# Prompt attention: the last query block's meta-token scores computed once for all heads, and a new order of value and turn work on the tensor engine

A Trainium2 kernel in raw Bass, reviewed for correctness before it was run.

## The reference

~~~python
import jax, jax.numpy as jnp
from jax import lax
import numpy as np
D_MODEL = 1024
BATCH = 1
SEQ = 1024
DEPTH = 1
DEC_BATCH = 8
DEC_SEQ = 4
PAST_LEN = 2048
PAGE_SIZE = 128
N_META = 16
RET_HEADS = 4
RET_DK = 128
RET_DV = 128
RET_CHUNK = 128
MLA_HEADS = 4
Q_LORA = 384
KV_LORA = 256
QK_NOPE = 128
QK_ROPE = 64
V_DIM = 128
D_FF = 2816
CONV_W = 3
ATTN_BLOCK = 128
ROPE_THETA = 10000.0
EPS = 1e-6
RET_W = RET_HEADS * RET_DV
MLA_W = MLA_HEADS * V_DIM
MIX_W = RET_W + MLA_W
SOFTMAX_SCALE = (QK_NOPE + QK_ROPE) ** -0.5
IN_WIDTHS = (RET_HEADS * RET_DK, RET_HEADS * RET_DK, RET_W, RET_W, Q_LORA, KV_LORA, QK_ROPE)
IN_W = sum(IN_WIDTHS)
IN_SPLITS = tuple(int(s) for s in np.cumsum(IN_WIDTHS)[:-1])
kernel_name = 'hybrid_retention_mla_convffn_step'
def rmsnorm(x, g):
    xf = x.astype(jnp.float32)
    y = xf * lax.rsqrt(jnp.mean(xf * xf, axis=-1, keepdims=True) + EPS)
    return (y * g.astype(jnp.float32)).astype(x.dtype)
def rope(x, pos):
    d = x.shape[-1]
    inv = ROPE_THETA ** (-jnp.arange(0, d, 2, dtype=jnp.float32) / d)
    ang = pos.astype(jnp.float32)[:, None] * inv[None, :]
    cos = jnp.cos(ang)[:, None, :]
    sin = jnp.sin(ang)[:, None, :]
    xf = x.astype(jnp.float32)
    x1, x2 = xf[..., : d // 2], xf[..., d // 2:]
    return jnp.concatenate([x1 * cos - x2 * sin, x1 * sin + x2 * cos], axis=-1).astype(x.dtype)
def retention_log_decay():
    return jnp.log1p(-jnp.exp2(-5.0 - jnp.arange(RET_HEADS, dtype=jnp.float32)))
def mixer_inputs(h, pos, w_in, g_q, w_uq, g_kv, w_uk):
    B, T, _ = h.shape
    z = h @ w_in
    q_r, k_r, v_r, g_r, c_q, c_kv, k_pe = jnp.split(z, IN_SPLITS, axis=-1)
    q_r = rope(q_r.reshape(B, T, RET_HEADS, RET_DK), pos)
    k_r = rope(k_r.reshape(B, T, RET_HEADS, RET_DK), pos) * (RET_DK ** -0.5)
    v_r = v_r.reshape(B, T, RET_HEADS, RET_DV)
    q = (rmsnorm(c_q, g_q) @ w_uq).reshape(B, T, MLA_HEADS, QK_NOPE + QK_ROPE)
    q_pe = rope(q[..., QK_NOPE:], pos)
    q_lat = jnp.einsum('bthn,chn->bthc', q[..., :QK_NOPE], w_uk)
    c_kv = rmsnorm(c_kv, g_kv)
    k_pe = rope(k_pe[:, :, None, :], pos)[:, :, 0, :]
    return q_r, k_r, v_r, g_r, q_lat, q_pe, c_kv, k_pe
def retention_chunk(state, q, k, v, log_gamma):
    L = q.shape[1]
    n = jnp.arange(L, dtype=jnp.float32)
    diff = n[:, None] - n[None, :]
    decay = jnp.where(diff >= 0, jnp.exp(log_gamma[:, None, None] * jnp.maximum(diff, 0.0)), 0.0)
    qf, kf, vf = q.astype(jnp.float32), k.astype(jnp.float32), v.astype(jnp.float32)
    scores = jnp.einsum('blhd,bmhd->bhlm', qf, kf) * decay[None]
    inner = jnp.einsum('bhlm,bmhe->blhe', scores, vf)
    q_dec = qf * jnp.exp((n + 1.0)[:, None] * log_gamma[None, :])[None, :, :, None]
    cross = jnp.einsum('blhd,bhde->blhe', q_dec, state)
    k_dec = kf * jnp.exp((L - 1.0 - n)[:, None] * log_gamma[None, :])[None, :, :, None]
    new_state = jnp.exp(L * log_gamma)[None, :, None, None] * state + jnp.einsum('blhd,blhe->bhde', k_dec, vf)
    return new_state, inner + cross
def retention_prompt(q, k, v, log_gamma):
    B, T = q.shape[0], q.shape[1]
    state0 = jnp.zeros((B, RET_HEADS, RET_DK, RET_DV), jnp.float32)
    state, o_meta = retention_chunk(state0, q[:, :N_META], k[:, :N_META], v[:, :N_META], log_gamma)
    nc = (T - N_META) // RET_CHUNK
    def to_chunks(a):
        return a[:, N_META:].reshape(B, nc, RET_CHUNK, a.shape[2], a.shape[3]).swapaxes(0, 1)
    def step(s, xs):
        return retention_chunk(s, xs[0], xs[1], xs[2], log_gamma)
    state, o = lax.scan(step, state, (to_chunks(q), to_chunks(k), to_chunks(v)))
    o = o.swapaxes(0, 1).reshape(B, nc * RET_CHUNK, RET_HEADS, RET_DV)
    return jnp.concatenate([o_meta, o], axis=1), state
def mla_attend(q_lat, q_pe, segments):
    qf = q_lat.astype(jnp.float32)
    pf = q_pe.astype(jnp.float32)
    scores = []
    for c_kv, k_pe, mask in segments:
        s = (jnp.einsum('bqhc,bkc->bhqk', qf, c_kv.astype(jnp.float32))
             + jnp.einsum('bqhr,bkr->bhqk', pf, k_pe.astype(jnp.float32))) * SOFTMAX_SCALE
        scores.append(jnp.where(mask, s, -jnp.inf))
    p = jax.nn.softmax(jnp.concatenate(scores, axis=-1), axis=-1)
    out = 0.0
    start = 0
    for c_kv, _, _ in segments:
        n = c_kv.shape[1]
        out = out + jnp.einsum('bhqk,bkc->bqhc', p[..., start:start + n], c_kv.astype(jnp.float32))
        start += n
    return out
def mla_prompt(q_lat, q_pe, c_kv, k_pe):
    B, T = q_lat.shape[0], q_lat.shape[1]
    mpos = jnp.arange(N_META)
    out_meta = mla_attend(q_lat[:, :N_META], q_pe[:, :N_META],
                          ((c_kv[:, :N_META], k_pe[:, :N_META], mpos[None, :] <= mpos[:, None]),))
    nb = (T - N_META) // ATTN_BLOCK
    kpos = jnp.arange(T)
    qb = q_lat[:, N_META:].reshape(B, nb, ATTN_BLOCK, MLA_HEADS, KV_LORA).swapaxes(0, 1)
    pb = q_pe[:, N_META:].reshape(B, nb, ATTN_BLOCK, MLA_HEADS, QK_ROPE).swapaxes(0, 1)
    starts = N_META + jnp.arange(nb) * ATTN_BLOCK
    def block(args):
        ql, qp, s0 = args
        qpos = s0 + jnp.arange(ATTN_BLOCK)
        return mla_attend(ql, qp, ((c_kv, k_pe, kpos[None, :] <= qpos[:, None]),))
    out = lax.map(block, (qb, pb, starts))
    out = out.swapaxes(0, 1).reshape(B, nb * ATTN_BLOCK, MLA_HEADS, KV_LORA)
    return jnp.concatenate([out_meta, out], axis=1)
def mixer_output(o_r, g_r, o_lat, w_uv, w_out):
    B, T = g_r.shape[0], g_r.shape[1]
    of = o_r.astype(jnp.float32)
    of = of * lax.rsqrt(jnp.mean(of * of, axis=-1, keepdims=True) + EPS)
    ret = of.reshape(B, T, RET_W) * jax.nn.silu(g_r.astype(jnp.float32))
    mla = jnp.einsum('bthc,chv->bthv', o_lat, w_uv.astype(jnp.float32)).reshape(B, T, MLA_W)
    return jnp.concatenate([ret, mla], axis=-1).astype(w_out.dtype) @ w_out
def conv_ffn(h, buf, w_up, conv_w, conv_b, w_down):
    u = h @ w_up
    T = u.shape[1]
    up = jnp.concatenate([buf.astype(u.dtype), u], axis=1)
    c = conv_b
    for j in range(CONV_W):
        c = c + conv_w[j] * up[:, j:j + T]
    a, g = jnp.split(c, 2, axis=-1)
    y = (jax.nn.silu(g) * a) @ w_down
    return y, up[:, up.shape[1] - (CONV_W - 1):]
def setup_inputs(seed: int = 0) -> dict:
    key = jax.random.key(seed)
    ks = jax.random.split(key, 24)
    n_pages = PAST_LEN // PAGE_SIZE
    n_used = DEC_BATCH * n_pages
    n_pool = n_used + n_used // 4
    def nrm(k, shape, scale=1.0):
        return jax.random.normal(k, shape, jnp.float32) * scale
    page_table = jax.random.permutation(ks[6], n_pool)[:n_used].reshape(DEC_BATCH, n_pages).astype(jnp.int32)
    return {
        'x_prompt': nrm(ks[0], (BATCH, SEQ, D_MODEL)),
        'x_sample': nrm(ks[1], (DEC_BATCH, DEC_SEQ, D_MODEL)),
        'cache_kv_latent': nrm(ks[2], (DEPTH, n_pool, PAGE_SIZE, KV_LORA)),
        'cache_k_rope': nrm(ks[3], (DEPTH, n_pool, PAGE_SIZE, QK_ROPE)),
        'state_retention': nrm(ks[4], (DEPTH, DEC_BATCH, RET_HEADS, RET_DK, RET_DV), 0.3),
        'state_ffn_conv': nrm(ks[5], (DEPTH, DEC_BATCH, CONV_W - 1, 2 * D_FF)),
        'page_table': page_table,
        'meta_tokens': nrm(ks[7], (N_META, D_MODEL)),
        'g_mix': 1.0 + nrm(ks[8], (DEPTH, D_MODEL), 0.01),
        'w_in': nrm(ks[9], (DEPTH, D_MODEL, IN_W), D_MODEL ** -0.5),
        'g_q': 1.0 + nrm(ks[10], (DEPTH, Q_LORA), 0.01),
        'w_uq': nrm(ks[11], (DEPTH, Q_LORA, MLA_HEADS * (QK_NOPE + QK_ROPE)), Q_LORA ** -0.5),
        'g_kv': 1.0 + nrm(ks[12], (DEPTH, KV_LORA), 0.01),
        'w_uk': nrm(ks[13], (DEPTH, KV_LORA, MLA_HEADS, QK_NOPE), KV_LORA ** -0.5),
        'w_uv': nrm(ks[14], (DEPTH, KV_LORA, MLA_HEADS, V_DIM), KV_LORA ** -0.5),
        'w_out': nrm(ks[15], (DEPTH, MIX_W, D_MODEL), MIX_W ** -0.5),
        'g_ffn': 1.0 + nrm(ks[16], (DEPTH, D_MODEL), 0.01),
        'w_up': nrm(ks[17], (DEPTH, D_MODEL, 2 * D_FF), D_MODEL ** -0.5),
        'conv_w': nrm(ks[18], (DEPTH, CONV_W, 2 * D_FF), CONV_W ** -0.5),
        'conv_b': nrm(ks[19], (DEPTH, 2 * D_FF), 0.01),
        'w_down': nrm(ks[20], (DEPTH, D_FF, D_MODEL), D_FF ** -0.5),
        'g_final': 1.0 + nrm(ks[21], (D_MODEL,), 0.01),
    }
def reference(x_prompt, x_sample, cache_kv_latent, cache_k_rope, state_retention, state_ffn_conv,
              page_table, meta_tokens, g_mix, w_in, g_q, w_uq, g_kv, w_uk, w_uv, w_out,
              g_ffn, w_up, conv_w, conv_b, w_down, g_final):
    B = x_prompt.shape[0]
    hp = jnp.concatenate([jnp.broadcast_to(meta_tokens.astype(x_prompt.dtype)[None], (B, N_META, D_MODEL)),
                          x_prompt], axis=1)
    Tp = hp.shape[1]
    pos_p = jnp.arange(Tp)
    hs = x_sample
    DB, Ls = hs.shape[0], hs.shape[1]
    past_len = page_table.shape[1] * PAGE_SIZE
    pos_s = past_len + jnp.arange(Ls)
    log_gamma = retention_log_decay()
    past_mask = jnp.ones((Ls, past_len), dtype=bool)
    self_mask = jnp.tril(jnp.ones((Ls, Ls), dtype=bool))
    kv_p, pe_p, ret_p, conv_p = [], [], [], []
    kv_s, pe_s, ret_s, conv_s = [], [], [], []
    for l in range(DEPTH):
        a = rmsnorm(hp, g_mix[l])
        q_r, k_r, v_r, g_r, q_lat, q_pe, c_kv, k_pe = mixer_inputs(a, pos_p, w_in[l], g_q[l], w_uq[l], g_kv[l], w_uk[l])
        o_r, st = retention_prompt(q_r, k_r, v_r, log_gamma)
        o_lat = mla_prompt(q_lat, q_pe, c_kv, k_pe)
        hp = hp + mixer_output(o_r, g_r, o_lat, w_uv[l], w_out[l])
        f, buf = conv_ffn(rmsnorm(hp, g_ffn[l]), jnp.zeros((B, CONV_W - 1, 2 * D_FF), hp.dtype),
                          w_up[l], conv_w[l], conv_b[l], w_down[l])
        hp = hp + f
        kv_p.append(c_kv)
        pe_p.append(k_pe)
        ret_p.append(st.astype(state_retention.dtype))
        conv_p.append(buf.astype(state_ffn_conv.dtype))
        a = rmsnorm(hs, g_mix[l])
        q_r, k_r, v_r, g_r, q_lat, q_pe, c_kv, k_pe = mixer_inputs(a, pos_s, w_in[l], g_q[l], w_uq[l], g_kv[l], w_uk[l])
        st, o_r = retention_chunk(state_retention[l].astype(jnp.float32), q_r, k_r, v_r, log_gamma)
        past_kv = cache_kv_latent[l][page_table].reshape(DB, past_len, KV_LORA)
        past_pe = cache_k_rope[l][page_table].reshape(DB, past_len, QK_ROPE)
        o_lat = mla_attend(q_lat, q_pe, ((past_kv, past_pe, past_mask), (c_kv, k_pe, self_mask)))
        hs = hs + mixer_output(o_r, g_r, o_lat, w_uv[l], w_out[l])
        f, buf = conv_ffn(rmsnorm(hs, g_ffn[l]), state_ffn_conv[l], w_up[l], conv_w[l], conv_b[l], w_down[l])
        hs = hs + f
        kv_s.append(c_kv)
        pe_s.append(k_pe)
        ret_s.append(st.astype(state_retention.dtype))
        conv_s.append(buf.astype(state_ffn_conv.dtype))
    y_prompt = rmsnorm(hp[:, N_META:], g_final)
    y_sample = rmsnorm(hs, g_final)
    return (y_prompt, y_sample,
            jnp.stack(kv_p), jnp.stack(pe_p), jnp.stack(ret_p), jnp.stack(conv_p),
            jnp.stack(kv_s), jnp.stack(pe_s), jnp.stack(ret_s), jnp.stack(conv_s))
_drawn_inputs = setup_inputs
def setup_inputs(seed=0):
    import zlib
    import numpy as np
    out = dict(_drawn_inputs(seed))
    spreads = {}
    factors = {'cache_k_rope': 4.216,
     'g_mix': 3.979,
     'g_q': 8.0,
     'g_kv': 5.921,
     'g_ffn': 5.739,
     'conv_b': 8.0,
     'g_final': 5.492}
    for name, (base, spread) in spreads.items():
        noise = np.random.default_rng([zlib.crc32(name.encode()), seed]).standard_normal(out[name].shape)
        drawn = base * np.exp(spread * noise) if base else spread * noise
        out[name] = __import__('jax').numpy.asarray(drawn.astype(out[name].dtype))
    for name, factor in factors.items():
        out[name] = (out[name] * factor).astype(out[name].dtype)
    return out
~~~

## The kernel before

This version passed the check below.

Parts that the change does not touch are left out, as marked.

~~~python
from contextlib import ExitStack, contextmanager
import numpy as np
import concourse.bass as bass
from concourse import mybir
F32 = mybir.dt.float32
F32R = mybir.dt.float32r
I32 = mybir.dt.int32
ALU = mybir.AluOpType
ACT = mybir.ActivationFunctionType
AX_X = mybir.AxisListType.X
P = 128
D = 1024
KD = D // P
DEC_B, DEC_T, META, SEQ = 8, 4, 16, 1024
NS = DEC_B * DEC_T
T0 = NS + META
TOK = T0 + SEQ
PROMPT0 = NS
TP = META + SEQ
NT = 1 + SEQ // P
H, DK = 4, 128
QL, KVL, RO = 384, 256, 64
QK = DK + RO
F = 2816
NF = F // P
PAST, PAGE = 2048, 128
NPAGE = PAST // PAGE
EPS = 1e-6
SCALE = float(QK) ** -0.5
GAMMA = [1.0 - 2.0 ** (-5 - h) for h in range(H)]
SCRATCH = {}
MASKED = -1.0e30
COLS = [(0, 358), (358, 358), (716, 356)]
def col0(j):
    return 0 if j == 0 else T0 + P * (j - 1)
def rows(j):
    return T0 if j == 0 else P
class Kit:
# ... lines 39 to 42 left out
    def sb(self, ctx, name, shape, dt=F32):
        return ctx.enter_context(self.nc.sbuf_tensor("s_" + name, list(shape), dt))
    def ps(self, ctx, name, banks):
        return ctx.enter_context(self.nc.psum_tensor("p_" + name, [P, banks, 512], F32))
    def sem(self, name):
        if self.phase_sems is None:
            return self.whole.enter_context(self.nc.semaphore(name))
        handle = self.nc.alloc_semaphore(name=name)
# ... lines 51 to 53 left out
    def phase(self):
# ... lines 55 to 69 left out
        for h in sems:
            self.nc.release_semaphore(h)
# ... lines 72 to 75 left out
def store_rows(eng, j, sample_dst, prompt_dst, src, sem):
    n = 0
    if j == 0:
        eng.dma_start(sample_dst[0:NS, :], src[0:NS]).then_inc(sem, 16)
        eng.dma_start(prompt_dst[0:META, :], src[NS:T0]).then_inc(sem, 16)
        n = 2
    else:
# ... lines 83 to 149 left out
GROUPS = [("kv", 2432, 320), ("cq", 2048, 384), ("q", 0, 512), ("k", 512, 512), ("v", 1024, 512), ("g", 1536, 512)]
def input_projection(kit, x, t, load_x, ident, xh, xl, gkv_row, gq_row, spill, outs):
    nc = kit.nc
    with ExitStack() as c:
# ... lines 154 to 199 left out
        NG = len(GROUPS)
# ... lines 201 to 398 left out
def retention(kit, t, spill, state_in, state_out_p, state_out_s, ident, mh, ml):
    nc = kit.nc
    NZ = 4
    with ExitStack() as c:
# ... lines 403 to 426 left out
        S = {n: kit.sem("rt_" + n) for n in (
# ... lines 428 to 434 left out
        with nc.Block() as block:
# ... lines 436 to 505 left out
            def _(dve):
                dve.wait_ge(S["tables"], 32)
                def k_part(j):
                    dve.wait_ge(S["turned"], 2 * j + 2)
                    if j >= 2:
                        dve.wait_ge(S["scored"], j - 1)
                    n = rows(j)
                    dve.tensor_copy(kf[:, j % 2, :, 0:n], heads(turn_b[:, 1, :])[:, :, 0:n]).then_inc(S["k_out"], 1)
                def keep_part(j):
                    n = rows(j)
                    dve.wait_ge(S["scored"], j + 1)
                    if j >= 2:
                        dve.wait_ge(S["out_done"], j - 1)
                    dve.tensor_tensor(pt[0:n, j % 2, :, 0:n], heads(score_b[0:n, 0, :])[:, :, 0:n],
                                      keep[0:n, min(j, 1), :, 0:n], ALU.mult).then_inc(S["kept"], 1)
                def state_part(j):
                    dve.wait_ge(S["state_done"], j + 1)
# ... lines 523 to 532 left out
                def gate_part(j):
# ... lines 534 to 539 left out
                    dve.tensor_tensor(og[0:n, j % 2], heads(out_b[0:n, j % 2, :]),
                                      rs[0:n, j, :].unsqueeze(2).to_broadcast([n, H, DK]), ALU.mult
                                      ).then_inc(S["scaled"], 1)
                    dve.wait_ge(S["scaled"], j + 1)
                    dve.tensor_tensor(og[0:n, j % 2], og[0:n, j % 2], heads(zt[0:n, j % NZ, 3, :]), ALU.mult
                                      ).then_inc(S["gated"], 1)
# ... lines 546 to 581 left out
            def _(pe):
# ... lines 583 to 603 left out
                for j in range(NT):
# ... lines 605 to 609 left out
                    for h in range(H):
                        m = pe.matmul(score_b[0:n, 0, h * P:h * P + n], kf[:, j % 2, h, 0:n], qf[:, j % 2, h, 0:n],
                                      start=True, stop=True)
                    m.then_inc(S["scored"], 1)
                    if j + 1 < NT:
                        turn(j + 1)
# ... lines 616 to 624 left out
                    if j >= 2:
                        pe.wait_ge(S["scaled"], j - 1)
                    if j == 0:
                        pe.wait_ge(S["q_own"], 1)
# ... lines 629 to 653 left out
def latent_projections(kit, t, spill, x, ident, w_uv, w_uk, kn, vt, qn, qp, kp):
    nc = kit.nc
    NZ = 4
    with ExitStack() as c:
# ... lines 658 to 667 left out
        S = {n: kit.sem("lp_" + n) for n in (
# ... lines 669 to 673 left out
        with nc.Block() as block:
# ... lines 675 to 694 left out
            def _(act):
                def turn_out(j):
                    n, c0 = rows(j), col0(j)
                    act.wait_ge(S["turned"], 2 * j + 1)
                    act.activation(zf[:, 0:4, c0:c0 + n], turn_b[:, 0, :].rearrange("p (k d) -> p k d", k=4)[:, :, 0:n],
                                   ACT.Copy).then_inc(S["turn_a"], 1)
                turn_out(0)
                for i, (kind, a, cols) in enumerate(items):
                    if i + 1 < NT:
                        turn_out(i + 1)
# ... lines 705 to 708 left out
                    else:
                        to = (kn if kind == "k" else qn)[:, a, cols[0]:cols[0] + cols[1]]
                        act.activation(to, proj_b[:, i % 3, 0:cols[1]], ACT.Copy).then_inc(S["proj_out"], 1)
            @block.vector
            def _(dve):
                def turn_out(j):
                    n, c0 = rows(j), col0(j)
                    dve.wait_ge(S["turned"], 2 * j + 2)
                    dve.tensor_copy(zf[:, 4, c0:c0 + n], turn_b[:, 1, 0:n])
                    dve.tensor_copy(kp[:, c0:c0 + n], turn_b[:, 1, P:P + n]).then_inc(S["turn_b"], 1)
                turn_out(0)
                dve.wait_ge(S["weights"], 64)
                def out_part(j):
                    n, c0 = rows(j), col0(j)
                    dve.wait_ge(S["rturned"], j + 1)
                    dve.tensor_copy(qp[:, :, c0:c0 + n], rturn_b[:, 0, 0:256].rearrange("p (a d) -> p a d", a=2)[:, :, 0:n]
                                    ).then_inc(S["r_out"], 1)
                for j in range(NT):
# ... lines 727 to 730 left out
                    z = rope_b[0:n, s, 0:H * RO].rearrange("p (h d) -> p h d", h=H)
                    half = RO // 2
                    if j >= 2:
                        dve.wait_ge(S["rturned"], j - 1)
                    dve.tensor_tensor(t1[0:n, s], z, rope[0:n, j, 0, :].unsqueeze(1).to_broadcast([n, H, RO]), ALU.mult)
                    for to, of in ((0, half), (half, 0)):
                        m = dve.tensor_tensor(t2[0:n, s, :, to:to + half], z[:, :, of:of + half],
                                              rope[0:n, j, 1, to:to + half].unsqueeze(1).to_broadcast([n, H, half]),
                                              ALU.mult)
                    m.then_inc(S["rotated"], 1)
# ... lines 741 to 746 left out
            def _(pe):
# ... lines 748 to 758 left out
                def rope_part(j):
                    n, c0 = rows(j), col0(j)
                    if j >= 2:
                        pe.wait_ge(S["rotated"], j - 1)
# ... lines 763 to 766 left out
                def rturn_part(j):
# ... lines 768 to 771 left out
                    for a in range(2):
                        m = pe.transpose(rturn_b[:, 0, a * P:a * P + n],
                                         t1[0:n, j % 2, 2 * a:2 * a + 2, :].rearrange("p h d -> p (h d)"),
                                         ident[0:n, 0:n])
                    m.then_inc(S["rturned"], 1)
                for i, (kind, a, cols) in enumerate(items):
                    if i + 1 < NT:
                        turn(i + 1)
                    if i < NT:
                        pe.wait_ge(S["turn_a"], i + 1)
                        pe.wait_ge(S["turn_b"], i + 1)
                    if i >= 3:
                        pe.wait_ge(S["proj_out"], i - 2)
                    if kind == "v":
                        n, c0 = rows(a), col0(a)
                        for k in range(2):
                            m = pe.matmul(proj_b[0:n, i % 3, :], zf[:, 3 + k, c0:c0 + n],
                                          w_uv[:, k].rearrange("p h n -> p (h n)"), start=k == 0, stop=k == 1)
                    else:
                        w, ks = (w_uk, (3, 4)) if kind == "k" else (w_uq, (0, 1, 2))
                        for k, zk in enumerate(ks):
                            m = pe.matmul(proj_b[:, i % 3, 0:cols[1]], w[:, k, a, 0:DK],
                                          zf[:, zk, cols[0]:cols[0] + cols[1]], start=k == 0, stop=k == len(ks) - 1)
                    m.then_inc(S["proj"], 1)
                    if i < NT:
                        rope_part(i)
                    if 1 <= i <= NT:
                        rturn_part(i - 1)
def prompt_attention(kit, t, ident, kn, vt, qn, qp, kp, mh, ml, qn_s, qp_s, pages):
    nc = kit.nc
    items = [(j, h) for j in range(NT) for h in range(H)]
    with ExitStack() as c:
        causal = kit.sb(c, "pa_causal", [P, P])
        pr = kit.sb(c, "pa_p", [P, 2, T0 + SEQ])
        pt = kit.sb(c, "pa_pt", [P, 2, NT, P])
        mx = kit.sb(c, "pa_mx", [P, len(items), 4])
        sm = kit.sb(c, "pa_sm", [P, len(items), 4])
        score_b = kit.ps(c, "pa_score", 4)
        extra_b = kit.ps(c, "pa_extra", 1)
        out_b = kit.ps(c, "pa_out", 1)
        turn_b = kit.ps(c, "pa_turn", 2)
        S = {n: kit.sem("pa_" + n) for n in (
            "causal", "zero", "scored", "masked", "max_a", "max_b", "max_c", "exped", "sum_a", "sum_b", "scaled",
            "turned", "act_out", "dve_out", "out_done", "hi_out", "lo_out")}
        def geometry(i):
            j, h = items[i]
            return (NS, META, 1) if j == 0 else (col0(j), P, j + 1)
        turns = []
        for i in range(len(items)):
            nb = geometry(i)[2]
            turns += [(i, b, min(b + 4, nb)) for b in range(0, nb, 4)]
        last_turn = {i: n for n, (i, _, _) in enumerate(turns)}
        first_turn = {i: n for n, (i, _, _) in reversed(list(enumerate(turns)))}
        def turn_out(eng, n):
            eng.wait_ge(S["act_out"] if n % 2 == 0 else S["dve_out"], n // 2 + 1)
        def scores(i):
            j, nq = items[i][0], geometry(i)[1]
            two = score_b[0:nq, 2 * (i % 2):2 * (i % 2) + 2, :].rearrange("p b n -> p (b n)")
            if j < NT - 1:
                return [(two[:, 0:META + P * j], NS, META + P * j)]
            return [(two[:, 0:P * j], T0, P * j), (extra_b[0:nq, 0, 0:META], NS, META)]
        with nc.Block() as block:
            @block.sync
            def _(sp):
                sp.dma_start(causal[:], t["causal"]).then_inc(S["causal"], 16)
                pages.load_table(sp)
                sp.wait_ge(pages.table, 16)
                for page in range(SEGP):
                    pages.load(sp, 0, page, "kv")
                for u in range(UNITS):
                    pages.wait_unit(sp, 0, u)
            @block.gpsimd
            def _(pool):
                pool.memset(pr[:, :, 0:NS], 0.0).then_inc(S["zero"], 1)
                pool.tensor_copy(qn_s[:], qn[:, :, 0:NS])
                pool.tensor_copy(qp_s[:], qp[:, :, 0:NS])
                pool.wait_ge(pages.table, 16)
                for page in range(SEGP):
                    pages.load(pool, 0, page, "pe")
            def copy_turn(n, eng):
                i, b0, b1 = turns[n]
                nq = geometry(i)[1]
                eng.wait_ge(S["turned"], n + 1)
                if i >= 2:
                    eng.wait_ge(S["out_done"], i - 1)
                runs = []
                if b0 == 0:
                    runs.append((0, 1, T0))
                    b0 = 1
                if b1 > b0:
                    runs.append((b0, b1, P))
                for x0, x1, nk in runs:
                    off = (x0 % 4) * P
                    src = turn_b[0:nk, n % 2, off:off + (x1 - x0) * P].rearrange("p (b q) -> p b q", q=P)[:, :, 0:nq]
                    dst = pt[0:nk, i % 2, x0:x1, 0:nq]
                    if n % 2 == 0:
                        m = nc.scalar.activation(dst, src, ACT.Copy)
                    else:
                        m = nc.vector.tensor_copy(dst, src)
                m.then_inc(S["act_out"] if n % 2 == 0 else S["dve_out"], 1)
            @block.scalar
            def _(act):
                def exp_part(i):
                    nq = geometry(i)[1]
                    act.wait_ge(S["max_c"], i + 1)
                    if i >= 2:
                        act.wait_ge(S["turned"], last_turn[i - 2] + 1)
                    for n, (region, k0, nk) in enumerate(scores(i)):
                        m = act.activation(pr[0:nq, i % 2, k0:k0 + nk], region, ACT.Exp,
                                           bias=mx[0:nq, i, 3:4], scale=SCALE, accum_out=sm[0:nq, i, n:n + 1])
                    m.then_inc(S["exped"], 1)
                def hi_part(i):
                    h, (q0, nq, _) = items[i][1], geometry(i)
                    act.wait_ge(S["out_done"], i + 1)
                    act.activation(mh[:, H + h, q0:q0 + nq], out_b[:, 0, 0:nq], ACT.Copy
                                   ).then_inc(S["hi_out"], 1)
                exp_part(0)
                for i in range(len(items)):
                    if i + 1 < len(items):
                        exp_part(i + 1)
                    for n in range(first_turn[i], last_turn[i] + 1):
                        if n % 2 == 0:
                            copy_turn(n, act)
                    if i:
                        hi_part(i - 1)
                hi_part(len(items) - 1)
            @block.vector
            def _(dve):
                dve.wait_ge(S["causal"], 16)
                def max_part(i):
                    j, nq = items[i][0], geometry(i)[1]
                    dve.wait_ge(S["scored"], i + 1)
                    parts = scores(i)
                    w = META if j == 0 else P
                    own = parts[0][0][:, parts[0][2] - w:]
                    dve.tensor_tensor(own, own, causal[0:nq, 0:w], ALU.add).then_inc(S["masked"], 1)
                    dve.wait_ge(S["masked"], i + 1)
                    for n, (region, _, _) in enumerate(parts):
                        m = dve.reduce_max(mx[0:nq, i, n:n + 1], region, AX_X)
                    m.then_inc(S["max_a"], 1)
                    dve.wait_ge(S["max_a"], i + 1)
                    most = mx[0:nq, i, 0:1]
                    if len(parts) == 2:
                        most = mx[0:nq, i, 2:3]
                        dve.tensor_tensor(most, mx[0:nq, i, 0:1], mx[0:nq, i, 1:2], ALU.max).then_inc(S["max_b"], 1)
                        dve.wait_ge(S["max_b"], i + 1 - H * (NT - 1))
                    dve.tensor_scalar(mx[0:nq, i, 3:4], most, -SCALE, None, ALU.mult).then_inc(S["max_c"], 1)
                def scale_part(i):
                    j, nq = items[i][0], geometry(i)[1]
                    dve.wait_ge(S["exped"], i + 1)
                    total = sm[0:nq, i, 0:1]
                    if j == NT - 1:
                        total = sm[0:nq, i, 2:3]
                        dve.tensor_tensor(total, sm[0:nq, i, 0:1], sm[0:nq, i, 1:2], ALU.add).then_inc(S["sum_a"], 1)
                        dve.wait_ge(S["sum_a"], i + 1 - H * (NT - 1))
                    dve.reciprocal(sm[0:nq, i, 3:4], total).then_inc(S["sum_b"], 1)
                    dve.wait_ge(S["sum_b"], i + 1)
                    p = pr[0:nq, i % 2, NS:T0 + P * j]
                    dve.tensor_scalar(p, p, sm[0:nq, i, 3:4], None, ALU.mult).then_inc(S["scaled"], 1)
                def lo_part(i):
                    h, (q0, nq, _) = items[i][1], geometry(i)
                    dve.wait_ge(S["hi_out"], i + 1)
                    dve.tensor_tensor(ml[:, H + h, q0:q0 + nq], out_b[:, 0, 0:nq],
                                      mh[:, H + h, q0:q0 + nq].bitcast(F32), ALU.subtract).then_inc(S["lo_out"], 1)
                max_part(0)
                for i in range(len(items)):
                    scale_part(i)
                    if i + 1 < len(items):
                        max_part(i + 1)
                    for n in range(first_turn[i], last_turn[i] + 1):
                        if n % 2:
                            copy_turn(n, dve)
                    if i:
                        lo_part(i - 1)
                lo_part(len(items) - 1)
            @block.tensor
            def _(pe):
                pe.wait_ge(S["zero"], 1)
                def score_part(i, extra=False):
                    (j, h), (q0, nq, _) = items[i], geometry(i)
                    half = 64 * (h % 2)
                    if extra:
                        pe.wait_ge(S["exped"], i)
                    elif i >= 2:
                        pe.wait_ge(S["exped"], i - 1)
                    pieces = [(region[:, a:min(a + 512, n)], k0 + a, min(512, n - a))
                              for region, k0, n in scores(i)[1 if extra else 0:2 if extra else 1]
                              for a in range(0, n, 512)]
                    for out, k0, nk in pieces:
                        pe.matmul(out, qn[:, h, q0:q0 + nq], kn[:, h, k0:k0 + nk], start=True, stop=False,
                                  skip_group_check=True)
                        m = pe.matmul(out, qp[half:half + 64, h // 2, q0:q0 + nq], kp[half:half + 64, k0:k0 + nk],
                                      start=False, stop=True, skip_group_check=True)
                    if extra or len(scores(i)) == 1:
                        m.then_inc(S["scored"], 1)
                def turn_part(i):
                    nq = geometry(i)[1]
                    pe.wait_ge(S["scaled"], i + 1)
                    for n in range(first_turn[i], last_turn[i] + 1):
                        _, b0, b1 = turns[n]
                        if n >= 2:
                            turn_out(pe, n - 2)
                        for b in range(b0, b1):
                            k0, nk = (0, T0) if b == 0 else (col0(b), P)
                            m = pe.transpose(turn_b[0:nk, n % 2, (b - b0) * P:(b - b0) * P + nq],
                                             pr[0:nq, i % 2, k0:k0 + nk], ident[0:nq, 0:nq])
                        m.then_inc(S["turned"], 1)
                def value_part(i):
                    h, (_, nq, nb) = items[i][1], geometry(i)
                    for n in range(first_turn[i], last_turn[i] + 1):
                        turn_out(pe, n)
                    if i:
                        pe.wait_ge(S["lo_out"], i)
                    for b in range(nb):
                        nk = T0 if b == 0 else P
                        m = pe.matmul(out_b[:, 0, 0:nq], vt[0:nk, b, h * DK:(h + 1) * DK], pt[0:nk, i % 2, b, 0:nq],
                                      start=b == 0, stop=b == nb - 1, skip_group_check=True)
                    m.then_inc(S["out_done"], 1)
                score_part(0)
                for i in range(len(items)):
                    if i + 1 < len(items):
                        score_part(i + 1)
                        if len(scores(i + 1)) == 2:
                            score_part(i + 1, extra=True)
                    turn_part(i)
                    if i:
                        value_part(i - 1)
                value_part(len(items) - 1)
GB = 4
QR = 32
SEGP = 8
HALVES = NPAGE // SEGP
UP2 = 2
UNITS = SEGP // UP2
SEGS = (DEC_B // GB) * HALVES
SLOT_KV, SLOT_PE = SEGP * GB * KVL, SEGP * GB * RO
SEG_W = SLOT_KV + SLOT_PE
UNIT_W = 2 * (KVL // P + 1) * GB * UP2 * PAGE
class Pages:
    def __init__(self, kit, x, page_sb, slots):
        self.kit, self.x, self.page_sb = kit, x, page_sb
        self.kv = [s[:, 0:SLOT_KV].rearrange("p (g b c) -> p g b c", g=SEGP, b=GB) for s in slots]
        self.pe = [s[:, SLOT_KV:SEG_W].rearrange("p (g b c) -> p g b c", g=SEGP, b=GB) for s in slots]
        self.table = kit.sem("page_table_in")
        self.unit_in = {k: [[kit.sem(f"unit_{k}{s}_{u}") for u in range(UNITS)] for s in range(2)]
                        for k in ("kv", "pe")}
    def load_table(self, sp):
        sp.dma_start(self.page_sb[:], self.x["page_table"].rearrange("(a b) p -> a (b p)", a=1)
                     ).then_inc(self.table, 16)
    def load(self, eng, s, p, kind, batches=range(GB)):
        cache = self.x["cache_kv_latent" if kind == "kv" else "cache_k_rope"]
        dst = (self.kv if kind == "kv" else self.pe)[s % 2]
        g, half = divmod(s, HALVES)
        for b in batches:
            at = (GB * g + b) * NPAGE + half * SEGP + p
            page = eng.value_load(self.page_sb[0:1, at:at + 1], min_val=0, max_val=cache.shape[1] - 1)
            eng.dma_start(dst[:, p, b, :], cache[0, bass.ds(page, 1)].rearrange("a k c -> (a k) c")
                          ).then_inc(self.unit_in[kind][s % 2][p // UP2], 16)
    def wait_unit(self, eng, s, u):
        for kind in ("kv", "pe"):
            eng.wait_ge(self.unit_in[kind][s % 2][u], (s // 2 + 1) * 16 * GB * UP2)
def decode_attention(kit, t, x, spill, ident, pages, keys_turned, w_uk, w_uv, qn_s, qp_s, mh, ml):
    nc = kit.nc
    UC_ = UP2 * PAGE
    with ExitStack() as c:
# ... lines 1037 to 1055 left out
        S = {n: kit.sem("da_" + n) for n in (
            "odd", "own", "own_v", "zero", "wt", "wt_out", "ql", "ql_out", "of", "of_out", "qpe_out",
            "filled", "left_act", "left_dve", "scored", "masked", "max_a", "max_b", "max_c", "max_d", "exped",
            "sum_a", "sum_b", "sum_c", "out_done", "taken", "normed", "oturned", "o_out", "uv", "hi_out", "lo_out")}
        fills = []
        place = {}
        for s in range(SEGS + 1):
            for u in range(UNITS):
                if s < SEGS:
                    place["unit", s, u] = len(fills)
                    fills += [("unit", s, u, cc, b) for cc in range(3) for b in range(0, GB, 2)]
                if u == 1 and s:
                    place["probs", s - 1] = len(fills)
                    fills += [("probs", s - 1, b) for b in range(0, SEGP, 4)]
                    if (s - 1) % HALVES == HALVES - 1:
                        fills += [("probs", s - 1, SEGP)]
        def span(kind, *key):
            n0 = place[(kind,) + key]
            n1 = n0
            while n1 < len(fills) and fills[n1][0:1 + len(key)] == (kind,) + key:
                n1 += 1
            return range(n0, n1)
        def wait_left(eng, n):
            eng.wait_ge(S["left_dve"] if n % 2 else S["left_act"], n // 2 + 1)
        def has_own(s):
            return s % HALVES == HALVES - 1
        def scores_of(s):
            return score_b[:, 2 * (s % 2):2 * (s % 2) + 2, :].rearrange("p b n -> p (b n)")
        def empty(eng, n, copy):
            kind, s = fills[n][0:2]
            bank = n % 3
            eng.wait_ge(S["filled"], n + 1)
            if kind == "unit":
                _, _, u, cc, b = fills[n]
                q = s * UNITS + u
                if q >= 2:
                    eng.wait_ge(S["scored"], q - 1)
                w = P if cc < 2 else RO
                m = copy(uf[0:w, q % 2, cc, b * UC_:(b + 2) * UC_], turn_b[0:w, bank, :])
# ... lines 1095 to 1103 left out
        def out_cols(g):
            return slice(g * GB * DEC_T, (g + 1) * GB * DEC_T)
        with nc.Block() as block:
            @block.sync
# ... lines 1108 to 1124 left out
            def _(pool):
                pool.memset(qlat[:], 0.0).then_inc(S["zero"], 1)
                pool.memset(qpe[:], 0.0).then_inc(S["zero"], 1)
                pool.wait_ge(S["odd"], 16)
                pool.wait_ge(S["zero"], 2)
                for h in range(H):
                    src = qp_s[0:RO, h // 2, :] if h % 2 == 0 else qpe_odd[:, h // 2, :]
# ... lines 1132 to 1140 left out
            def _(act):
# ... lines 1142 to 1147 left out
                def exp_part(s):
# ... lines 1149 to 1153 left out
                    if has_own(s):
                        act.activation(sm[:, s, 2:3], mx[:, s - 1, 3:4], ACT.Exp, bias=mx[:, s, 4:5], scale=SCALE)
                        act.activation(pr[:, SEGP * PAGE:], misc_b[:, 0, 0:DEC_T], ACT.Exp, bias=mx[:, s, 4:5],
                                       scale=SCALE, accum_out=sm[:, s, 1:2]).then_inc(S["exped"], 1)
                    else:
                        act.activation(sm[:, s, 1:2], mx[:, s, 3:4], ACT.Copy, scale=0.0).then_inc(S["exped"], 1)
                def wait_turned(s):
                    act.wait_ge(S["filled"], span("probs", s)[-1] + 1)
# ... lines 1162 to 1181 left out
            def _(dve):
                def copy(dst, src):
                    return dve.tensor_copy(dst, src)
                dve.wait_ge(S["ql"], 1)
                dve.wait_ge(S["zero"], 2)
                for cc in range(2):
                    for h in range(H):
# ... lines 1189 to 1196 left out
                def max_part(s):
                    dve.wait_ge(S["scored"], (s + 1) * UNITS)
                    if has_own(s):
                        own = misc_b[:, 0, 0:DEC_T]
                        dve.tensor_tensor(own, own, own_mask[:], ALU.add).then_inc(S["masked"], 1)
                        dve.reduce_max(mx[:, s, 0:1], scores_of(s), AX_X)
                        dve.wait_ge(S["masked"], s // HALVES + 1)
                        dve.reduce_max(mx[:, s, 1:2], own, AX_X).then_inc(S["max_a"], 1)
                        dve.wait_ge(S["max_a"], s // HALVES + 1)
                        dve.tensor_tensor(mx[:, s, 2:3], mx[:, s, 0:1], mx[:, s, 1:2], ALU.max
                                          ).then_inc(S["max_b"], 1)
                        dve.wait_ge(S["max_b"], s // HALVES + 1)
                        dve.tensor_tensor(mx[:, s, 3:4], mx[:, s, 2:3], mx[:, s - 1, 3:4], ALU.max
                                          ).then_inc(S["max_c"], 1)
                    else:
                        dve.reduce_max(mx[:, s, 3:4], scores_of(s), AX_X).then_inc(S["max_c"], 1)
                    dve.wait_ge(S["max_c"], s + 1)
                    dve.tensor_scalar(mx[:, s, 4:5], mx[:, s, 3:4], -SCALE, None, ALU.mult).then_inc(S["max_d"], 1)
                def sum_part(s):
                    g = s // HALVES
                    dve.wait_ge(S["exped"], s + 1)
                    dve.tensor_tensor(sm[:, s, 3:4], sm[:, s, 0:1], sm[:, s, 1:2], ALU.add).then_inc(S["sum_a"], 1)
                    dve.wait_ge(S["sum_a"], g + 1)
                    dve.scalar_tensor_tensor(out=sm[:, s, 4:5], in0=sm[:, s - 1, 0:1], scalar=sm[:, s, 2:3],
                                             in1=sm[:, s, 3:4], op0=ALU.mult, op1=ALU.add).then_inc(S["sum_b"], 1)
                    dve.wait_ge(S["sum_b"], g + 1)
                    dve.reciprocal(sm[:, s, 5:6], sm[:, s, 4:5]).then_inc(S["sum_c"], 1)
                def take_part(s):
# ... lines 1225 to 1272 left out
            def _(pe):
# ... lines 1274 to 1326 left out
                def score(s, u):
# ... lines 1328 to 1331 left out
                    if s >= 2 and u == 0:
                        pe.wait_ge(S["exped"], s - 1)
                    m = scored_cols(
                        lambda b: score_b[QR * b:QR * (b + 1), 2 * (s % 2) + u * UC_ // 512,
                                          (u * UC_) % 512:(u * UC_) % 512 + UC_],
                        lambda cc, b: uf[0:(P if cc < 2 else RO), q % 2, cc, b * UC_:(b + 1) * UC_], g)
                    if u == UNITS - 1 and has_own(s):
                        pe.wait_ge(S["taken"], s)
                        m = scored_cols(
                            lambda b: misc_b[QR * b:QR * (b + 1), 0, 0:DEC_T],
                            lambda cc, b: own_f[0:(P if cc < 2 else RO), cc,
                                                (GB * g + b) * DEC_T:(GB * g + b + 1) * DEC_T], g)
                    m.then_inc(S["scored"], 1)
                def weigh(s):
                    g = s // HALVES
# ... lines 1347 to 1378 left out
                for s in range(SEGS + 1):
                    for u in range(UNITS):
# ... lines 1381 to 1386 left out
                        if u == 1 and s:
                            pe.wait_ge(S["exped"], s)
                            for n in span("probs", s - 1):
                                fill(n)
# ... lines 1391 to 1394 left out
def output_projection(kit, x, xs, xp, mh, ml, h_all, ident, par):
    nc = kit.nc
    with ExitStack() as c:
# ... lines 1398 to 1412 left out
        NB = 25
# ... lines 1414 to 1421 left out
        with nc.Block() as block:
            @block.sync
            def _(sp):
# ... lines 1425 to 1428 left out
                for i in range(total):
# ... lines 1430 to 1441 left out
                    if j == 0:
                        sp.dma_start(xt[0:NS, i % 3, :], xs[:, cols]).then_inc(loaded[i % 3], 16)
                        sp.dma_start(xt[NS:T0, i % 3, :], x["meta_tokens"][:, cols]).then_inc(loaded[i % 3], 16)
                    else:
                        sp.dma_start(xt[:, i % 3, :], xp[P * (j - 1):P * j, cols]).then_inc(loaded[i % 3], 16)
# ... lines 1447 to 1514 left out
UW = DEC_B * (DEC_T + 2)
UP = UW + 2
UALL = UP + TP
UC = UALL - 2
def conv_ffn(kit, x, y, ident, xh, xl, h_all, par, ys, yp):
    nc = kit.nc
    NO = 2 + 2 * DEC_B
    PAIRS = NF // 2
    ND = 2 * NT
    with ExitStack() as c:
# ... lines 1525 to 1527 left out
        with ExitStack() as c2:
# ... lines 1529 to 1543 left out
            NBANK = 2 * NF // 4
            S = {n: kit.sem("ff_" + n) for n in (
# ... lines 1546 to 1549 left out
            K = ("a", "g")
# ... lines 1551 to 1556 left out
            with nc.Block() as block:
                @block.sync
                def _(sp):
# ... lines 1560 to 1585 left out
                    for n, buf in enumerate(state_rows):
                        c0, c1 = n * 2048, min((n + 1) * 2048, 2 * F)
                        sp.wait_ge(S["st_out"], min(4 * (n + 1), NBANK))
                        sp.dma_start(y["ffn_conv_prompt"][0, 0][:, c0:c1], buf[0:2, 0:c1 - c0]
                                     ).then_inc(S["stored"], 16)
                        sp.dma_start(y["ffn_conv_sample"][0].rearrange("b r f -> (b r) f")[:, c0:c1],
                                     buf[2:NO, 0:c1 - c0]).then_inc(S["stored"], 16)
                    sp.wait_ge(S["stored"], 16 * (NT + 2 * len(state_rows)))
                @block.gpsimd
                def _(pool):
# ... lines 1596 to 1620 left out
                    def pair(n, last):
# ... lines 1622 to 1631 left out
                        if not last:
                            params(n * 2 + 2, 0, 0)
                            params(n * 2 + 2, 0, 1)
                    pool.memset(u[:, :, UW:UP], 0.0).then_inc(S["zero"], 1)
                    pool.memset(eps[:], EPS).then_inc(S["zero"], 1)
                    lo_part(0, 0)
                    lo_part(0, 1)
# ... lines 1639 to 1645 left out
                def _(act):
# ... lines 1647 to 1677 left out
                    def pair(n, last):
# ... lines 1679 to 1689 left out
                        act_hi(n * 2 + 1, 1)
                    act.wait_ge(S["zero"], 2)
                    hi_part(0, 0)
                    hi_part(0, 1)
# ... lines 1694 to 1830 left out
def layer(nc, x, t, y):
    spill = {n: nc.dram_tensor("z_" + n, [TOK, w], F32, **SCRATCH).ap() for n, _, w in GROUPS}
# ... lines 1833 to 1842 left out
    with ExitStack() as c:
# ... lines 1844 to 1848 left out
        def load_x(sp, xt, j, sem):
            if j == 0:
                sp.dma_start(xt[0:NS, 0, :], xs).then_inc(sem, 16)
                sp.dma_start(xt[NS:T0, 0, :], x["meta_tokens"]).then_inc(sem, 16)
            else:
                sp.dma_start(xt[:, j % 3, :], xp[P * (j - 1):P * j, :]).then_inc(sem, 16)
# ... lines 1855 to 1938 left out
_INS = ["x_prompt", "x_sample", "cache_kv_latent", "cache_k_rope", "state_retention", "state_ffn_conv",
        "page_table", "meta_tokens", "g_mix", "w_in", "g_q", "w_uq", "g_kv", "w_uk", "w_uv", "w_out",
        "g_ffn", "w_up", "conv_w", "conv_b", "w_down", "g_final"]
_OUTS = [("y_prompt", (1, SEQ, D)), ("y_sample", (DEC_B, DEC_T, D)),
# ... lines 1943 to 1946 left out
def kernel(**inputs):
# ... lines 1948 to 1952 left out
    aps = {n: nc.dram_tensor("in_" + n, a.shape, mybir.dt.from_np(a.dtype), kind="ExternalInput").ap()
           for n, a in arrays.items()}
    outs = {n: nc.dram_tensor("out_" + n, s, F32, kind="ExternalOutput").ap() for n, s in _OUTS}
# ... lines 1956 to 1959 left out
~~~

## The change

The last query block has 1040 keys, so its 16 meta-token scores do not fit in the two score banks and previously went through a single shared bank, once per head. The change computes these scores for all four heads at the start of the phase into one PSUM bank and copies them to a small SBUF tile. The maximum and the exponential then read that tile, so score work no longer waits on the previous item's exponential through the shared bank. The tensor engine also runs the previous item's value product before the current item's transposes, filling the time in which the current probabilities are still being scaled.

~~~diff
--- before.py
+++ after.py
@@ -801,8 +801,9 @@
     nc = kit.nc
     items = [(j, h) for j in range(NT) for h in range(H)]
     with ExitStack() as c:
         causal = kit.sb(c, "pa_causal", [P, P])
+        meta_s = kit.sb(c, "pa_meta", [P, H, META])
         pr = kit.sb(c, "pa_p", [P, 2, T0 + SEQ])
         pt = kit.sb(c, "pa_pt", [P, 2, NT, P])
         mx = kit.sb(c, "pa_mx", [P, len(items), 4])
         sm = kit.sb(c, "pa_sm", [P, len(items), 4])
@@ -810,9 +811,9 @@
         extra_b = kit.ps(c, "pa_extra", 1)
         out_b = kit.ps(c, "pa_out", 1)
         turn_b = kit.ps(c, "pa_turn", 2)
         S = {n: kit.sem("pa_" + n) for n in (
-            "causal", "zero", "scored", "masked", "max_a", "max_b", "max_c", "exped", "sum_a", "sum_b", "scaled",
+            "causal", "zero", "meta", "meta_out", "scored", "masked", "max_a", "max_b", "max_c", "exped", "sum_a", "sum_b", "scaled",
             "turned", "act_out", "dve_out", "out_done", "hi_out", "lo_out")}
         def geometry(i):
             j, h = items[i]
             return (NS, META, 1) if j == 0 else (col0(j), P, j + 1)
@@ -828,9 +829,9 @@
             j, nq = items[i][0], geometry(i)[1]
             two = score_b[0:nq, 2 * (i % 2):2 * (i % 2) + 2, :].rearrange("p b n -> p (b n)")
             if j < NT - 1:
                 return [(two[:, 0:META + P * j], NS, META + P * j)]
-            return [(two[:, 0:P * j], T0, P * j), (extra_b[0:nq, 0, 0:META], NS, META)]
+            return [(two[:, 0:P * j], T0, P * j), (meta_s[0:nq, items[i][1], :], NS, META)]
         with nc.Block() as block:
             @block.sync
             def _(sp):
                 sp.dma_start(causal[:], t["causal"]).then_inc(S["causal"], 16)
@@ -897,8 +898,12 @@
                 hi_part(len(items) - 1)
             @block.vector
             def _(dve):
                 dve.wait_ge(S["causal"], 16)
+                dve.wait_ge(S["meta"], 1)
+                dve.tensor_copy(meta_s[:], extra_b[:, 0, 0:H * META].rearrange("p (h m) -> p h m", h=H)
+                                ).then_inc(S["meta_out"], 1)
+                dve.wait_ge(S["meta_out"], 1)
                 def max_part(i):
                     j, nq = items[i][0], geometry(i)[1]
                     dve.wait_ge(S["scored"], i + 1)
                     parts = scores(i)
@@ -946,25 +951,30 @@
                 lo_part(len(items) - 1)
             @block.tensor
             def _(pe):
                 pe.wait_ge(S["zero"], 1)
-                def score_part(i, extra=False):
+                def meta_part():
+                    q = slice(col0(NT - 1), col0(NT - 1) + P)
+                    for h in range(H):
+                        half = 64 * (h % 2)
+                        out = extra_b[:, 0, h * META:(h + 1) * META]
+                        pe.matmul(out, qn[:, h, q], kn[:, h, NS:T0], start=True, stop=False, skip_group_check=True)
+                        m = pe.matmul(out, qp[half:half + 64, h // 2, q], kp[half:half + 64, NS:T0],
+                                      start=False, stop=True, skip_group_check=True)
+                    m.then_inc(S["meta"], 1)
+                def score_part(i):
                     (j, h), (q0, nq, _) = items[i], geometry(i)
                     half = 64 * (h % 2)
-                    if extra:
-                        pe.wait_ge(S["exped"], i)
-                    elif i >= 2:
+                    if i >= 2:
                         pe.wait_ge(S["exped"], i - 1)
-                    pieces = [(region[:, a:min(a + 512, n)], k0 + a, min(512, n - a))
-                              for region, k0, n in scores(i)[1 if extra else 0:2 if extra else 1]
-                              for a in range(0, n, 512)]
+                    region, k0, n = scores(i)[0]
+                    pieces = [(region[:, a:min(a + 512, n)], k0 + a, min(512, n - a)) for a in range(0, n, 512)]
                     for out, k0, nk in pieces:
                         pe.matmul(out, qn[:, h, q0:q0 + nq], kn[:, h, k0:k0 + nk], start=True, stop=False,
                                   skip_group_check=True)
                         m = pe.matmul(out, qp[half:half + 64, h // 2, q0:q0 + nq], kp[half:half + 64, k0:k0 + nk],
                                       start=False, stop=True, skip_group_check=True)
-                    if extra or len(scores(i)) == 1:
-                        m.then_inc(S["scored"], 1)
+                    m.then_inc(S["scored"], 1)
                 def turn_part(i):
                     nq = geometry(i)[1]
                     pe.wait_ge(S["scaled"], i + 1)
                     for n in range(first_turn[i], last_turn[i] + 1):
@@ -986,17 +996,16 @@
                         nk = T0 if b == 0 else P
                         m = pe.matmul(out_b[:, 0, 0:nq], vt[0:nk, b, h * DK:(h + 1) * DK], pt[0:nk, i % 2, b, 0:nq],
                                       start=b == 0, stop=b == nb - 1, skip_group_check=True)
                     m.then_inc(S["out_done"], 1)
+                meta_part()
                 score_part(0)
                 for i in range(len(items)):
                     if i + 1 < len(items):
                         score_part(i + 1)
-                        if len(scores(i + 1)) == 2:
-                            score_part(i + 1, extra=True)
-                    turn_part(i)
                     if i:
                         value_part(i - 1)
+                    turn_part(i)
                 value_part(len(items) - 1)
 GB = 4
 QR = 32
 SEGP = 8
~~~

## The check

The check is the build for the chip, then a run in the instruction-level simulator with its race detector on. The run must end, and the outputs must be finite and agree with the reference within bounds. The ways it can end:

A. it passes
B. a data race: two accesses to the same memory (SBUF, PSUM or DRAM) that nothing orders, a PSUM bank conflict among them
C. a semaphore race: a wait that different increments can meet, or an increment or clear that is not ordered with a wait and can change what the wait sees
D. deadlock or hang: instructions wait on each other for ever, whether the build finds the cycle, the simulator stops, or the run times out
E. NaN or inf turns up in an output or on the way
F. wrong values: finite, but they differ from the reference by more than the check allows
G. a read of memory that was never written or still holds another tile's data, or an access out of bounds
H. the build refuses the kernel: no space, an operand or instruction that the hardware rules do not allow, or a check of the builder such as low-precision accumulation
I. the chip stops the program with an error

## The review, before the run

**Order on PE, the riskiest edit.** Trip i is now `score_part(i + 1)`, `value_part(i - 1)`, `turn_part(i)`.
- `value_part(i-1)` needs the copies of item i-1 and `lo_out >= i-1`.
- Those copies run in trip i-1 of ACT and DVE, behind `exp_part(i)` and `max_part(i)`. These need `scored >= i+1`, given by `score_part(i)` in PE trip i-1.
- `lo_part(i-2)` closes DVE trip i-1 and needs `hi_part(i-2)`, which needs `out_done >= i-1` from `value_part(i-2)`, also in PE trip i-1.
- `turn_part(i)` needs `scaled >= i+1`. That needs `exp_part(i)`, which runs in ACT trip i-1.
- Inside the last block an item has three turns, so turn n waits for turn n-2 of the same item. That copy sits behind `exp_part(i+1)` on ACT or `max_part(i+1)` on DVE where there is an item i+1, and `score_part(i+1)` has then already been issued.
- No edge points forward, so there is no cycle. The tail `value_part(35)` follows `turn_part(35)`.

**Buffers under the new order.**
- `out_b`: PE rewrites it after `pe.wait_ge(S["lo_out"], i)`, and `lo_part` itself follows `hi_out`. Safe.
- `pt`: `copy_turn` waits `out_done >= i-1`, so the value product of item i-2 has finished. Safe.
- `turn_b`: bank n%2 is rewritten only after `turn_out(pe, n - 2)`. Safe.
- `pr`: `exp_part(i)` waits for the last turn of item i-2. Safe.

None of these relied on turns preceding values within a trip.

**`extra_b`.** PE writes it only in `meta_part`, and DVE reads it once after `dve.wait_ge(S["meta"], 1)`. The increment is on the last of eight matmuls. Four groups share the bank in disjoint columns 0:64. Each group finishes before the next `start=True`. The Trainium skill's PSUM page says a starting matmul clears written bits and not data, so finished columns survive. Retention already uses this pattern for its four heads in `score_b`.

**`meta_s`.** The copy writes all of [128, 4, 16], so no element is left unwritten. DVE waits `meta_out` before its own reads. ACT reads it after `max_c`, which DVE increments later than that wait, so the order carries over. The tile is never rewritten.

**`score_b` and `scored`.** `scored` now rises exactly once per item, 36 in all, and `max_part` waits i+1. The bank pair is reused after `exped >= i-1`, that is after `exp_part(i-2)`. The dropped `extra` wait on `exped >= i` protected only the shared extra bank, which is no longer rewritten. The `max_b` and `sum_a` offsets of 32 still give 1 to 4.

**Start.** DVE waits for `meta` before anything else useful. PE needs only `zero` before issuing it, and Pool's first instruction gives that.

**Indices and values.** `col0(8)` is 944, so the query slice is 944:1072, the end of TOK. Keys are `NS:T0`, 16 columns. The no-rope and rope halves match `score_part`, including the 64-partition half for odd heads. These keys all precede the queries, so no mask is needed. Item 32+h selects `items[i][1]`, the right head. The exponential applies the same scale and bias and still writes columns `NS:T0`.

**Build.** PSUM stays at 4+1+1+2 = 8 banks. Two more phase semaphores are small against the 256 on the core, of which some are reserved. Matmul operands have the forms used before, and `meta_s` is read only by DVE and ACT.

**Least trusted.** SBUF space for the 256 extra bytes per partition, because `layer` is not shown. The phase's own tiles were 19456 bytes. Keys, queries and values are 65600, `mh` and `ml` about 68608, one page slot 40960, and weights and small tiles roughly 10000. That is near 204600, assuming the second slot shares memory with other buffers. The Trainium skill's SBUF page gives about 208 KiB usable, 212992 bytes. Some kilobytes seem to remain, but hidden tiles could eat them.

Chances: A 89%, B 2%, C 1%, D 2%, E 0.5%, F 1.5%, G 0.5%, H 3%, I 0.5%.

Forecast: A

## The result

The version failed with a data race.

~~~text
PsumBankConflict: PSUM bank conflict (core 0): PE WRITE(p_pa_extra) and the earlier PE WRITE(p_pa_extra) both use PSUM bank 4, partitions 0-31, and nothing orders them: the earlier instruction is PE instruction #1835 and engine PE is only synchronized with PE instructions through #1833. PSUM collision: two Tensor Engine matmuls from different row tiles (stationary operands at SBUF partitions 0 and 64, tiling mode 64x128) write the same PSUM bank quadrant (partitions 0-127 and 0-127) without ordering. The PE array runs different row tiles of one tiling mode concurrently; on trn2 this is NRT error 1004 (PSUM_COLLISION) at 4 or more fp32 columns per matmul and silently wrong sums at 1-2 columns. Order the two with a semaphore wait, or put them on different banks. (neuron-cc's scheduler fences such pairs, in a pass concourse does not run; Tile serializes the accesses to each PSUM bank.)
Prior Instruction I-5711 :  PE Matmult out=[dt.float32@p_pa_extra_set:[[512, 128], [1, 16]]] in=[dt.float32@s_wide_set+15360:[[16400, 64], [1, 16]], dt.float32@s_wide_set+14128:[[16400, 64], [1, 128]]] start_tensor_calc=False stop_tensor_calc=True tile_size=(64, 128) tile_position=(0, 0) 
Current Instruction I-5713 :  PE Matmult out=[dt.float32@p_pa_extra_set+16:[[512, 128], [1, 16]]] in=[dt.float32@s_wide_set+1064960:[[16400, 64], [1, 16]], dt.float32@s_wide_set+1063728:[[16400, 64], [1, 128]]] start_tensor_calc=False stop_tensor_calc=True tile_size=(64, 128) tile_position=(64, 0) 
~~~

## The repair

A later version passed the same check. Against the failing version:

~~~diff
--- before.py
+++ after.py
@@ -893,19 +893,19 @@
                     for n in range(first_turn[i], last_turn[i] + 1):
                         if n % 2 == 0:
                             copy_turn(n, act)
                     if i:
                         hi_part(i - 1)
                 hi_part(len(items) - 1)
             @block.vector
             def _(dve):
                 dve.wait_ge(S["causal"], 16)
-                dve.wait_ge(S["meta"], 1)
+                dve.wait_ge(S["meta"], H)
                 dve.tensor_copy(meta_s[:], extra_b[:, 0, 0:H * META].rearrange("p (h m) -> p h m", h=H)
                                 ).then_inc(S["meta_out"], 1)
                 dve.wait_ge(S["meta_out"], 1)
                 def max_part(i):
                     j, nq = items[i][0], geometry(i)[1]
                     dve.wait_ge(S["scored"], i + 1)
                     parts = scores(i)
                     w = META if j == 0 else P
                     own = parts[0][0][:, parts[0][2] - w:]
@@ -951,22 +951,24 @@
                 lo_part(len(items) - 1)
             @block.tensor
             def _(pe):
                 pe.wait_ge(S["zero"], 1)
                 def meta_part():
                     q = slice(col0(NT - 1), col0(NT - 1) + P)
                     for h in range(H):
                         half = 64 * (h % 2)
                         out = extra_b[:, 0, h * META:(h + 1) * META]
+                        if h:
+                            pe.wait_ge(S["meta"], h)
                         pe.matmul(out, qn[:, h, q], kn[:, h, NS:T0], start=True, stop=False, skip_group_check=True)
                         m = pe.matmul(out, qp[half:half + 64, h // 2, q], kp[half:half + 64, NS:T0],
                                       start=False, stop=True, skip_group_check=True)
-                    m.then_inc(S["meta"], 1)
+                        m.then_inc(S["meta"], 1)
                 def score_part(i):
                     (j, h), (q0, nq, _) = items[i], geometry(i)
                     half = 64 * (h % 2)
                     if i >= 2:
                         pe.wait_ge(S["exped"], i - 1)
                     region, k0, n = scores(i)[0]
                     pieces = [(region[:, a:min(a + 512, n)], k0 + a, min(512, n - a)) for a in range(0, n, 512)]
                     for out, k0, nk in pieces:
                         pe.matmul(out, qn[:, h, q0:q0 + nq], kn[:, h, k0:k0 + nk], start=True, stop=False,
~~~

## Which parts matter

Each of these was run through the same check:

- only the part of the repair at lines 902 to 902 (from `dve.wait_ge(S["meta"], 1)`) of the failing version: failed with a data race, as before
- only the part of the repair at lines 960 to 960 (from `pe.matmul(out, qn[:, h, q], kn[:, h, NS:T0], start=True, stop=False, s`) of the failing version: deadlocked ("DeadlockException: Deadlock detected! / simulate(): machine quiescent with 46 timeline(s) still parked — deadlock: /   core 0 I-4858: parked on DeviceAcquire { device: Engine { engine: Activation, component: WAIT_STAGE }, role: OTHER, parts: DeviceParts { mask: 65535, mode: 0 } }")
- only the part of the repair at lines 963 to 963 (from `m.then_inc(S["meta"], 1)`) of the failing version: failed with a data race, as before
- the repair without its part at lines 902 to 902 (from `dve.wait_ge(S["meta"], 1)`) of the failing version: failed with a data race ("PsumBankConflict: PSUM bank conflict (core 0): DVE READ(p_pa_extra) and the earlier PE WRITE(p_pa_extra) both use PSUM bank 4, partitions 0-31, and nothing orders them: the earlier instruction is PE instruction #1838 and engine DVE is only synchronized with PE instructions through #1835. Two engines may not access one 2048-byte PSUM bank within the same 32-partition quadrant at the same time, reads included and whether or not their bytes overlap (here partitions 0-127 on PE and 0-127 on DVE): the bank is one single-ported RAM per partition and the hardwa")
- the repair without its part at lines 960 to 960 (from `pe.matmul(out, qn[:, h, q], kn[:, h, NS:T0], start=True, stop=False, s`) of the failing version: failed with a data race, as before
- the repair without its part at lines 963 to 963 (from `m.then_inc(S["meta"], 1)`) of the failing version: deadlocked ("DeadlockException: Deadlock detected! / simulate(): machine quiescent with 46 timeline(s) still parked — deadlock: /   core 0 I-4858: parked on DeviceAcquire { device: Engine { engine: Activation, component: WAIT_STAGE }, role: OTHER, parts: DeviceParts { mask: 65535, mode: 0 } }")

## Why

**The fault.** `meta_part` puts the scores of all four heads into the one bank of `extra_b`, with no wait between the heads:

- `out = extra_b[:, 0, h * META:(h + 1) * META]`
- `half = 64 * (h % 2)`
- `m = pe.matmul(out, qp[half:half + 64, h // 2, q], kp[half:half + 64, NS:T0],`

The no-rope matmul takes all 128 partitions. The rope matmul takes 64, starting at partition 0 for even heads and 64 for odd heads. Successive heads therefore write one bank, all four quadrants, from two row tiles of the 64x128 mode.

**How the message comes about.** The earlier instruction writes at offset 0 and the current one at offset 16. These are `h * META` for h = 0 and h = 1, and both have `start_tensor_calc=False`, so they are the rope matmuls of heads 0 and 1.

The operands agree. With rows of 16400 elements, 64 * 16400 + 14128 = 1063728 and 64 * 16400 + 15360 = 1064960. Those are the same columns 64 partitions further down, and the tile positions are (0, 0) and (64, 0).

Head 0's rope matmul is PE #1835, while PE is known to be ordered only through #1833. Program order on the engine does not count as ordering here. Neither does head 1's full-height matmul, which the code places between the two. The disjoint columns do not help, because the rule goes by bank and quadrant.

**Why the earlier kernel passed.** There each head's use of `extra_b` began with `pe.wait_ge(S["exped"], i)`. That exponential follows the maximum, which follows `scored` from the previous item's extra matmuls, so a completed wait separated the two row tiles. In `score_b`, item i uses bank pair i % 2, and with H = 4 the parity of i is the parity of h, so the rope matmuls into each pair all come from one row tile. The change removed the per-head wait and issued the four heads back to back into that bank.

**The repair.** All three parts are needed, as the runs show.

- `pe.wait_ge(S["meta"], h)` gives the order: head h starts only after the rope matmul of head h-1 has signalled completion. Without it the same race returns.
- The indented `m.then_inc(S["meta"], 1)` supplies one increment per head. Without it the run deadlocks. In PE code order the wait of trip h = 1 comes first, and the only increment comes after the loop, on head 3's last matmul. PE waits for its own later instruction.
- `dve.wait_ge(S["meta"], H)` matches the new count. With the old value 1, DVE is released after head 0 (PE ordered through #1835) and nothing orders its read of the bank after PE #1838's write. The tool reports that conflict.

The DVE line alone, or the increment alone, leaves the first race as it was. The PE wait alone deadlocks, for the reason given above.

This is a cure and does not merely silence the check, since the increment sits on the matmul whose write must have finished. The passing version keeps `meta_s`, the removal of `extra` and the swap of `value_part` and `turn_part`, so none of these is by itself the fault; what mattered was that the per-head wait went away with `extra`.

**Not settled.** What PE #1833 is, and which wait the parked Activation instruction I-4858 belongs to, are not shown. Issuing the heads as 0, 2, 1, 3 with a single wait at the change of half might also do (not run).

## On a chip

Harm is possible: the Trainium skill's PSUM page measured that TensorE writes from different row tiles of one tiling mode into one bank and quadrant raise error 1004 at four or more fp32 columns, and these matmuls write 16. In this code a full-height matmul of head 1 stands between the two rope matmuls, and nothing shown tells whether they would still overlap on silicon.

## The review in hindsight

The review forecast A and gave B 2%. The step that fell short is "Four groups share the bank in disjoint columns 0:64. Each group finishes before the next `start=True`." It tested the shared bank only against the written-bits rule and took program order on PE as ordering enough. It did not ask which rows of the array each matmul used.

The support it called on holds for the written bits but not for row tiles: "Retention already uses this pattern for its four heads in `score_b`." Retention's operands are `kf[:, j % 2, h, 0:n]` and `qf[:, j % 2, h, 0:n]`, which start at partition 0 for every head. Only one row tile is involved there.

The review even noted "the 64-partition half for odd heads", but only to check values. Setting `half = 64 * (h % 2)` beside the single bank of `extra_b` would have shown row tiles 0, 64, 0, 64 with no wait between them.

It also wrote that the dropped wait "protected only the shared extra bank, which is no longer rewritten". The bank is still written for four heads in turn in `meta_part`, and the old wait was what separated the two row tiles.

Its trace of the reordered value and turn work and its worry about SBUF space concerned parts that the passing version keeps.

## What to carry to other kernels

When matmuls are gathered into one PSUM bank, list for each the start partition and height of its operands as well as its output columns. Two matmuls of one tiling mode from different row tiles that write the same bank and quadrant need a wait that covers the earlier one's completion or an explicit drain between them, or else different banks, even when they write disjoint columns on the same engine. When a change drops a wait, ask what else that wait ordered. When a semaphore changes from one increment per group to one per item, recheck every waiter's count.
